# A change to a kernel

A Trainium2 kernel in Tile for eight cores. Each change is traced through the code before it is run; then its result is given, and at the end why.

## The inputs

From the reference program:

~~~python
D_MODEL = 2048
BATCH = 1
SEQ = 256
DEPTH = 1
GDN_HEADS = 8
GDN_DK = 128
GDN_DV = 128
GDN_CONV = 4
GDN_CHUNK = 64
FOX_HEADS = 8
FOX_DH = 128
FOX_BLOCK = 128
MEM_LEN = 256
MEM_HEADS = 4
MEM_DH = 256
D_FF = 4 * D_MODEL
N_BRANCH = 3
EPS = 1e-6
GDN_QK = GDN_HEADS * GDN_DK
GDN_V = GDN_HEADS * GDN_DV
GDN_QKV = 2 * GDN_QK + GDN_V
FOX_W = FOX_HEADS * FOX_DH
MEM_W = MEM_HEADS * MEM_DH
IN_SPLITS = (GDN_QKV, GDN_V, GDN_HEADS, GDN_HEADS, FOX_W, FOX_W, FOX_W, FOX_HEADS, MEM_W, N_BRANCH * D_MODEL)
D_IN = 2 * GDN_QK + 2 * GDN_V + 2 * GDN_HEADS + 3 * FOX_W + FOX_HEADS + MEM_W + N_BRANCH * D_MODEL
kernel_name = "hybrid_gdn_fox_memory_block"
_drawn_inputs = setup_float32
def setup_float32(seed: int = 0) -> dict:
    key = jax.random.key(0)
    ks = jax.random.split(key, 24)
    L, D = DEPTH, D_MODEL
    nrm = lambda k, shape, fan_in: jax.random.normal(k, shape, jnp.float32) * (fan_in ** -0.5)
    gain = lambda k, shape: 1.0 + 0.02 * jax.random.normal(k, shape, jnp.float32)
    a_log = jnp.log(jax.random.uniform(ks[5], (L, GDN_HEADS), jnp.float32, 1.0, 16.0))
    dt = jnp.exp(jax.random.uniform(ks[6], (L, GDN_HEADS), jnp.float32, np.log(1e-3), np.log(1e-1)))
    dt_bias = dt + jnp.log(-jnp.expm1(-dt))
    return {
        "x": jax.random.normal(ks[0], (BATCH, SEQ, D), jnp.float32),
        "mem": jax.random.normal(ks[1], (BATCH, MEM_LEN, D), jnp.float32),
        "g_mix": gain(ks[2], (L, D)),
        "w_in": nrm(ks[3], (L, D, D_IN), D),
        "conv_w": nrm(ks[4], (L, GDN_CONV, GDN_QKV), GDN_CONV),
        "a_log": a_log,
        "dt_bias": dt_bias,
        "gdn_norm_g": gain(ks[7], (L, GDN_DV)),
        "fox_b_f": jax.random.uniform(ks[8], (L, FOX_HEADS), jnp.float32, 1.0, 4.0),
        "fox_q_norm": gain(ks[9], (L, FOX_DH)),
        "fox_k_norm": gain(ks[10], (L, FOX_DH)),
        "g_mem": gain(ks[11], (L, D)),
        "w_mem_kv": nrm(ks[12], (L, D, 2 * MEM_W), D),
        "mem_q_norm": gain(ks[13], (L, MEM_DH)),
        "mem_k_norm": gain(ks[14], (L, MEM_DH)),
        "w_up_gdn": nrm(ks[15], (L, GDN_V, D), GDN_V),
        "w_up_fox": nrm(ks[16], (L, FOX_W, D), FOX_W),
        "w_up_mem": nrm(ks[17], (L, MEM_W, D), MEM_W),
        "w_out": nrm(ks[18], (L, D, D), D),
        "g_mlp": gain(ks[19], (L, D)),
        "w_ff1": nrm(ks[20], (L, D, D_FF), D),
        "w_ff2": nrm(ks[21], (L, D_FF, D), D_FF),
    }
def setup_float32(seed=0):
    import zlib
    import numpy as np
    out = dict(_drawn_inputs(seed))
    spreads = {}
    factors = {'g_mix': 4.197,
     'gdn_norm_g': 8.0,
     'fox_q_norm': 8.0,
     'fox_k_norm': 8.0,
     'g_mem': 8.0,
     'mem_q_norm': 8.0,
     'mem_k_norm': 8.0,
     'g_mlp': 3.354}
    for name, (base, spread) in spreads.items():
        noise = np.random.default_rng([zlib.crc32(name.encode()), seed]).standard_normal(out[name].shape)
        drawn = base * np.exp(spread * noise) if base else spread * noise
        out[name] = __import__('jax').numpy.asarray(drawn.astype(out[name].dtype))
    for name, factor in factors.items():
        out[name] = (out[name] * factor).astype(out[name].dtype)
    return out
def setup_inputs():
    return {k: jnp.asarray(v).astype(jnp.bfloat16) for k, v in setup_float32(0).items()}
~~~

## The kernel

This version passes the check below. Parts that the changes do not touch are left out, as marked.

~~~python
import numpy as np
import ml_dtypes
import concourse.bass as bass
from concourse import mybir
from concourse.replica_groups import get_hbm_peer
AF = mybir.ActivationFunctionType
ALU = mybir.AluOpType
AX = mybir.AxisListType
BF = mybir.dt.bfloat16
F32 = mybir.dt.float32
ALL = ("core_a", "core_b", "hbm")
EPS = 1e-6
def input_shard_spec():
    cols3 = (None, None, ALL)
    return {
        "g_mlp": (None, ALL),
        "a_log": (None, ALL), "dt_bias": (None, ALL), "fox_b_f": (None, ALL),
        "w_up_gdn": cols3, "w_up_fox": cols3, "w_up_mem": cols3,
        "w_out": cols3, "w_ff1": cols3,
        "w_ff2": (None, ALL, None),
    }
def _tables():
# ... lines 23 to 32 left out
    for l in range(7):
        w = 1 << l
        J, I = i[:, None], i[None, :]
        b[:, 3 + l] = (I // (2 * w) == J // (2 * w)) & ((I // w) % 2 == 1) & ((J // w) % 2 == 0)
    return f, b.astype(ml_dtypes.bfloat16)
def kernel(tc, ins, outs):
    nc = tc.nc
    V, S, G, T, D = nc.vector, nc.scalar, nc.gpsimd, nc.tensor, nc.sync
    out = outs[0]
    ftab_np, btab_np = _tables()
    ftab_d = nc.inline_tensor(ftab_np, name="ftab")
# ... lines 44 to 47 left out
    with tc.sbuf_pool(name="sb", bufs=1) as sb, tc.psum_pool(name="pb", bufs=3) as pb, \
            tc.psum_pool(name="pg", bufs=3) as pg, tc.psum_pool(name="po", bufs=2) as po:
        def st(shape, dt, name, **kw):
            return sb.tile(shape, dt, name=name, **kw)
        def big(name, shape=None, dt=F32):
            return pb.tile(shape or [128, 512], dt, name=name, tag="big")
        def chain(name, shape=None, dt=F32):
            return pg.tile(shape or [128, 512], dt, name=name, tag="chain")
        def small(name, shape=None, dt=F32):
            return po.tile(shape or [128, 512], dt, name=name, tag="small")
        loads = []
        def after(i, *prev):
            for p in prev:
                tc.add_manual_dep(i.ins, p.ins.name, dep_order, reason="order")
            return i
        win_n = [3]
        def row(*insts):
            for a, b in zip(insts, insts[1:]):
                after(b, a)
        def ld(out_, in_):
            i = D.dma_start(out=out_, in_=in_).ins
            if loads:
                tc.add_manual_dep(i, loads[-1].name, dep_order, reason="load order")
            if len(loads) >= 5:
                tc.add_manual_dep(i, loads[-win_n[0]].name, dep_sync, reason="load window")
            loads.append(i)
        class Order:
            def __init__(self, eng):
                self.eng, self.last = eng, []
            def __getattr__(self, op):
                f = getattr(self.eng, op)
                def run(*a, **k):
                    i = after(f(*a, **k), *self.last)
                    self.last = [i]
                    return i
                return run
# ... lines 84 to 90 left out
        def rows_of(src, r0, n, c0, w):
            return src[bass.ds(r0, n), bass.ds(c0, w)].rearrange("(a p) f -> p a f", p=128)
        win, wkv = ins["w_in"][0], ins["w_mem_kv"][0]
        btab = st([128, 10, 128], BF, "btab")
        ftab = st([128, 4, 128], F32, "ftab")
        ident = btab[:, 0, :]
# ... lines 97 to 123 left out
        for tt in range(2):
# ... lines 125 to 130 left out
        ld(Wqkv[:, :, 2, :], rows_of(win, mine, 1024, hp + 2048, 256))
        ld(ftab[:], ftab_d[:, :, :])
        ld(btab[:, 1:, :], btab_d[:, 1:, :])
        mt = st([128, 2, 1024], BF, "mt", tag="mt")
# ... lines 135 to 142 left out
        for tt in range(2):
# ... lines 144 to 152 left out
        def load_ff1(j, tag):
            t = st([128, 8, 1024], BF, f"W1{j}", tag=tag)
            for i in range(4):
                r0 = 1024 * j + 256 * i
                ld(t[:, 2 * i:2 * i + 2, :], ins["w_ff1"][0, r0:r0 + 256, :].rearrange("(a p) f -> p a f", p=128))
            return t
        OT = [None] + [st([128, 8, 256], BF, f"OT{b}", tag=f"ot{b}") for b in (1, 2)]
        OA = [st([128, 8, 128], BF, f"OA{h}", tag=f"oa{h}") for h in range(2)]
# ... lines 161 to 163 left out
        mR = st([128, 1024], F32, "mR", tag="mR")
        mvR = st([128, 258], F32, "mvR")
        YT = st([128, 2, 8, 256], BF, "YT")
        X2 = st([128, 2, 8, 256], BF, "X2")
        zvR = st([128, 2, 256], BF, "zvR")
        fR = st([128, 2, 256], F32, "fR", tag="fR")
        def collective(bufs, n):
            return tc.collective(replica_groups=[list(range(8))], shared_outs=[t[:] for t in bufs], sems=n)
        def gather(cc, sems, dst, src, a2a=False):
            sem = sems.pop(0)
            pat = dict(rearrange="R p S f -> S p R f") if a2a else dict(repeat="R p f -> S p R f")
            inc = cc.remote_dma_broadcast_einops(dst, src, remote_sem=sem, **pat)
            cc.wait_inc(sem, inc, acquire=[dst])
        sent = []
        def swap(cc, sems, pairs, ns=2500):
            use = [sems.pop(0) for _ in pairs]
            for arm in tc.SwitchCoreId([mybir.EngineType.Pool], n=128):
                p = get_hbm_peer(arm.pa)
                for sem, (dst, src) in zip(use, pairs):
                    sent[:] = [cc.remote_dma(dst, src, remote_sem=sem, pid=p.peer_pid, routing_id=p.peer_routing_id,
                                             dma_engine_mask=p.peer_dma_mask)]
            for sem, (dst, _) in zip(use, pairs):
                cc.wait_inc(sem, bin(p.peer_dma_mask).count("1"), acquire=[dst], expected_ns=ns)
        with collective([OT[1], OT[2], *OA, scR, kR, qvR, mR, mvR, zvR, fR, YT, X2], 15) as cc:
# ... lines 188 to 194 left out
            V.memset(cst[:, 4:8], 0.5)
            def powr(dst, src, scale, eps, e=-0.5):
                n = src.shape[-1]
                G.tensor_scalar(dst, src, scale, eps, op0=ALU.mult, op1=ALU.add)
                o = 0 if e < 0 else 4
                G.tensor_tensor(dst, dst, cst[:, o:o + n], op=ALU.pow)
            gx = st([128, 24], F32, "gx")
            warm = st([128, 512], BF, "warm", tag="ctv")
            V.memset(warm[:], 0.0)
            wp = small("wp")
            for _ in range(9):
                T.matmul(wp[:], lhsT=warm[:, 0:128], rhs=warm[:], start=True, stop=True)
            def gcols(src, dst, name):
                n = src.shape[0]
                ps = small("gp" + name, [128, n], BF)
                T.transpose(ps[:], src[:], btab[:n, 0, :n])
                V.tensor_copy(dst, ps[:])
            ev = [None, None, None]
            seq = []
            def transposed(src, dst, g0, name, first=(), dfirst=(), pool=chain, VE=V, SE=S):
                for i in range(2):
                    ps = pool(f"tp{name}{i}", [128, 4, 256], BF)
                    for kb in range(4):
                        for tt in range(2):
                            c = (4 * i + kb) * 128
                            ev[2] = after(T.transpose(ps[:, kb, tt * 128:tt * 128 + 128], src[:, tt, c:c + 128], ident), *first)
                    d = dst[:, 4 * i:4 * i + 4, :]
                    g = gx[:, g0 + 4 * i:g0 + 4 * i + 4]
                    for kb in range(4):
                        if kb % 2 == 0:
                            ev[0] = after(VE.tensor_scalar(d[:, kb, :], ps[:, kb, :], g[:, kb:kb + 1], None, op0=ALU.mult), *dfirst)
                        else:
                            ev[1] = SE.activation(d[:, kb, :], ps[:, kb, :], AF.Copy, scale=g[:, kb:kb + 1])
            XT = st([128, 16, 256], BF, "XT", tag="xT")
            gcols(rows[0], gx[:, 0:8], "a")
# ... lines 230 to 237 left out
            def proj_t(j, off, ps):
                mms = [T.matmul(ps[:, :256], lhsT=Wqkv[:, kb, j, bass.ds(off, 128)], rhs=XT[:, kb, :],
                                start=kb == 0, stop=kb == 7) for kb in range(8)]
                if pj:
                    after(mms[0], *pj)
                pj[:] = [mms[-1]]
                return ps
            def add_t(ps, rec):
                return T.matmul(ps, lhsT=ident, rhs=rec, start=False, stop=True, skip_group_check=True)
            sc = small("sc", [128, 2, 24])
            for tt in range(2):
                for kb in range(8):
# ... lines 250 to 252 left out
            swap(cc, sems, [(scR[:], scS[:])])
            cw = small("cw", [128, 3, 4], BF)
            for j in range(3):
                T.transpose(cw[:, j, :], rowc[:, j, :], btab[:4, 0, :4])
# ... lines 257 to 262 left out
            kS = st([128, 256], BF, "kS", tag="kS")
            S.copy(kS[:], proj_t(0, oth, chain("kP"))[:, :256])
            kps = proj_t(0, own, big("kps"))
            swap(cc, sems, [(kR[:], kS[:])])
# ... lines 267 to 273 left out
            S.activation(rst[:, 0:2], rst[:, 0:2], AF.Ln)
            rexp = S.activation(rst[:, 0:2], rst[:, 0:2], AF.Exp, scale=-0.5)
            rx, rm = rst[:, 0:2], rst[:, 2:4]
            qvS = st([128, 2, 256], BF, "qvS")
            S.copy(qvS[:, 0, :], proj_t(1, oth, chain("qP"))[:, :256])
            qps = proj_t(1, own, big("qps"))
            vcp = after(S.copy(qvS[:, 1, :], proj_t(2, oth, chain("vP"))[:, :256]), rexp)
            rbp = small("rbp", [128, 256])
            for tt in range(2):
                mm = T.matmul(rbp[:, tt * 128:tt * 128 + 128], lhsT=rst[:, tt:tt + 1].to_broadcast([128, 128]),
                              rhs=ftab[:, 0, :], start=True, stop=True)
                after(mm, *pj)
                pj[:] = [mm]
            vps = proj_t(2, own, big("vps"))
            swap(cc, sems, [(qvR[:], qvS[:])])
            H = {}
            def conv_silu(ps, j, name):
                cp = st([128, 260], BF, "cp" + name)
                G.memset(cp[:, 0:3], 0.0)
                cpi = V.tensor_tensor(cp[:, 3:259], ps[:, :256], rbc[:], op=ALU.mult)
                c = (big if name == "v" else chain)("cv" + name)
                for i in range(4):
                    mm = T.matmul(c[:, :256], lhsT=dw[:, 4 * j + i, :], rhs=cp[:, i:i + 256], start=i == 0, stop=i == 3)
                    mm0 = mm if i == 0 else mm0
                t = st([128, 256], F32, "ct" + name, tag="ct" + name)
                ta = after(S.activation(t[:], c[:, :256], AF.Tanh, scale=0.5), bt)
                o = st([128, 256], BF, "cs" + name, tag="cs" + name)
                oi = V.scalar_tensor_tensor(o[:], t[:], 1.0, c[:, :256], op0=ALU.add, op1=ALU.mult)
# ... lines 302 to 324 left out
            S.activation(ea[:], hbf[:, 0:1], AF.Exp)
            after(S.activation(ab[:], ab[:], AF.Exp, scale=-1.0), vcp)
            lnv = S.activation(ab[:], ab[:], AF.Ln, bias=1.0)
            V.scalar_tensor_tensor(sp[:], sp[:], 0.0, ab[:], op0=ALU.max, op1=ALU.add)
            gd = st([128, 2], F32, "gd")
            gdi = V.tensor_scalar(gd[:], sp[:, :, 0], ea[:], -1.0, op0=ALU.mult, op1=ALU.mult)
            spf = sp[:, :, 1]
            bt = after(S.activation(beta[:], sv[:, :, 0], AF.Tanh, scale=0.5), lnv)
            V.tensor_scalar(beta[:], beta[:], 0.5, 0.5, op0=ALU.mult, op1=ALU.add)
            after(add_t(kps[:, :256], kR[:]), *pj)
            k2 = conv_silu(kps, 1, "k")
            row(gdi, H["k"][0])
            Up = ftab[:, 1, :]
            gm = st([128, 2, 128], F32, "gm", tag="gm")
            for tt in range(2):
                gmi = after(V.tensor_scalar(gm[:, tt, :], ftab[:, 2, :], gd[:, tt:tt + 1], None, op0=ALU.mult), H["k"][0])
            MT = st([128, 8, 256], BF, "MT", tag="MT")
            gcols(rows[2], gx[:, 16:24], "m")
            transposed(mt, MT[:], 16, "m", [H["k"][2]], [gmi])
            aq = after(add_t(qps[:, :256], qvR[:, 0, :]), ev[2])
            dp = small("dp", [128, 3, 128])
            dp0 = T.matmul(dp[:, 0, :], lhsT=gm[:, 0, :], rhs=Up, start=True, stop=True)
            T.matmul(dp[:, 1, :], lhsT=gm[:, 1, :], rhs=Up, start=True, stop=True)
            T.matmul(dp[:, 2, :], lhsT=gm[:, 0, :], rhs=onesf[:], start=True, stop=False)
            dp3 = T.matmul(dp[:, 2, :], lhsT=gd[:, 1:2].to_broadcast([128, 128]), rhs=Up, start=False, stop=True)
            dte = st([128, 3, 128], F32, "dte")
# ... lines 351 to 364 left out
            for idx, a in ((0, k2), (2, q2)):
                sq = st([128, 256], BF, f"sq{idx}", tag=f"sq{idx}")
                sqi.append(S.activation(sq[:], a[:], AF.Square))
                nqk = small(f"nqk{idx}", [128, 2])
                for tt in range(2):
                    T.matmul(nqk[:, tt:tt + 1], lhsT=sq[:, tt * 128:tt * 128 + 128], rhs=ones[:, 0:1], start=True, stop=True)
                V.tensor_scalar(nq[:, idx:idx + 2], nqk[:], 4 * EPS, None, op0=ALU.add)
                if idx == 0:
                    V.reciprocal(r2b[:], nq[:, 0:2])
                    V.tensor_tensor(r2b[:], r2b[:], beta[:], op=ALU.mult)
                else:
                    V.tensor_scalar(eq[:], nq[:, 2:4], 128.0 * EPS, None, op0=ALU.mult)
                ps = chain(f"kk{idx}", [128, 3, 128])
                T.matmul(ps[:, 0, :], lhsT=k2[:, 0:128], rhs=a[:, 0:128], start=True, stop=True)
                T.matmul(ps[:, 1, :], lhsT=k2[:, 128:256], rhs=a[:, 128:256], start=True, stop=True)
                T.matmul(ps[:, 2, :], lhsT=k2[:, 0:128], rhs=a[:, 128:256], start=True, stop=True)
                prods.append(ps)
            kk, kq = prods
            CT = [st([128, 128], BF, f"CT{tt}") for tt in range(2)]
            for tt in range(2):
                cti = V.scalar_tensor_tensor(CT[tt][:], kk[:, tt, :], r2b[:, tt:tt + 1], dts[:, tt, :], op0=ALU.mult, op1=ALU.mult)
            BT = st([128, 128], BF, "BT")
            PT = st([128, 3, 128], BF, "PT")
# ... lines 388 to 392 left out
            for l in range(7):
                for tt in range(2):
                    m = st([128, 128], BF, f"Cm{l}{tt}")
                    (V if l < 3 else G).tensor_tensor(m[:], CT[tt][:], btab[:, 3 + l, :], op=ALU.mult)
                    Cm[l][tt] = m
            TA = [None, None]
            for tt in range(2):
                u0 = chain(f"u0{tt}", [128, 128], BF)
                T.transpose(u0[:], Cm[0][tt][:], ident)
                TA[tt] = st([128, 2, 128], BF, f"TA{tt}")
                V.tensor_tensor(TA[tt][:, 0, :], ident, u0[:], op=ALU.subtract)
                V.tensor_tensor(TA[tt][:, 1, :], ident, Cm[0][tt][:], op=ALU.subtract)
            for l in range(1, 7):
                for tt in range(2):
# ... lines 407 to 409 left out
                    U = st([128, 128], BF, f"U{l}{tt}", tag=f"U{tt}", bufs=2)
                    S.copy(U[:], ps[:, 2, :])
                    if l < 6:
                        T.matmul(ps[:, 0, :], lhsT=t[:, 1, :], rhs=U[:], start=True, stop=True)
                    T.matmul(ps[:, 1, :], lhsT=U[:], rhs=t[:, 1, :], start=True, stop=True)
                    n = st([128, 2, 128], BF, f"TN{l}{tt}", tag=f"TN{tt}", bufs=2)
                    lo = 0 if l < 6 else 1
                    V.tensor_tensor(n[:, lo:, :], t[:, lo:, :], ps[:, lo:2, :], op=ALU.subtract)
                    TA[tt] = n
            add_t(vps[:, :256], qvR[:, 1, :])
            v2 = conv_silu(vps, 2, "v")
            rinv = st([128, 2], F32, "rinv")
            powr(rinv[:], nq[:, 0:2], 0.25, 0.0, e=0.5)
            vtp = small("vtp", [128, 2, 128], BF)
            for tt in range(2):
                T.transpose(vtp[:, tt, :], v2[:, tt * 128:tt * 128 + 128], ident)
            Vr = st([128, 2, 128], BF, "Vr")
            for tt in range(2):
                V.tensor_scalar(Vr[:, tt, :], vtp[:, tt, :], rinv[:, tt:tt + 1], None, op0=ALU.mult)
            Z = st([128, 2, 128], BF, "Z")
# ... lines 430 to 442 left out
            V.tensor_scalar(gqk[:], gc[:, 1:2], gc[:, 2:3], 128.0 ** -0.5, op0=ALU.mult, op1=ALU.mult)
            gmm = st([128, 2], F32, "gmm")
            V.tensor_tensor(gmm[:], gc[:, 3:5], gc[:, 5:7], op=ALU.mult)
            V.tensor_scalar(gmm[:], gmm[:], 256.0 ** -0.5, None, op0=ALU.mult)
            mS = st([128, 1024], F32, "mS", tag="xt0")
            def proj_n(act, rhs, n, tt, ps, chained=True, first=True):
                for kb in range(8):
                    mm = T.matmul(ps[:, :n], lhsT=act[:, kb, tt * 128:tt * 128 + 128], rhs=rhs(kb), start=kb == 0 and first, stop=kb == 7,
                                  skip_group_check=not first)
                    if kb == 0 and seq:
                        after(mm, seq[0])
                if chained:
                    seq[:] = [mm]
                return ps
            for w, act in ((1, MT), (0, XT)):
# ... lines 458 to 460 left out
                d = mS[:, 512 * w:512 * w + 512]
                S.copy(d[:, 0:256], ps[:, 0:256])
                V.tensor_copy(d[:, 256:512], ps[:, 256:512])
            after(S.activation(junk[:], mt[:, 0, :], AF.Square, accum_out=mvS[:, 256:257]), sqi[1])
# ... lines 465 to 467 left out
            for tt in range(2):
                proj_n(MT, lambda kb: Wm[:, kb, 2, bass.ds(oth, 128)], 128, tt, ps[:, tt * 128:tt * 128 + 128])
            S.copy(mvS[:, 0:256], ps[:, 0:256])
            ps = big("mvO")
            for tt in range(2):
                proj_n(MT, lambda kb: Wm[:, kb, 2, bass.ds(own, 128)], 128, tt, ps[:, tt * 128:tt * 128 + 128])
            mvo = st([128, 256], F32, "mvo")
            V.tensor_copy(mvo[:], ps[:, 0:256])
            swap(cc, sems, [(mR[:], mS[:]), (mvR[:], mvS[:])])
            zvS = st([128, 2, 256], BF, "zvS")
            fS = st([128, 2, 256], F32, "fS", tag="mt")
            def pe(i):
                after(i, *seq)
                seq[:] = [i]
            def TM(*a, **k):
                pe(T.matmul(*a, **k))
            def TT(*a):
                pe(T.transpose(*a))
            def pool(i):
                after(i, *sent)
                sent[:] = [i]
            for js, dst, rec in ((0, fS, fR), (2, zvS, zvR)):
                ps = big(f"pP{js}")
                for tt in range(2):
                    c = slice(tt * 256, tt * 256 + 256)
                    proj_n(XT, lambda kb: Wz[:, kb, js:js + 2, bass.ds(oth, 128)], 256, tt, ps[:, c])
                    S.copy(dst[:, tt, :], ps[:, c])
                swap(cc, sems, [(rec[:], dst[:])])
            fO, zO = chain("fO"), chain("zO")
            for js, ps in ((0, fO), (2, zO)):
                for tt in range(2):
                    proj_n(XT, lambda kb: Wz[:, kb, js:js + 2, bass.ds(own, 128)], 256, tt, ps[:, tt * 256:tt * 256 + 256], first=tt == 0)
            VV, SS = Order(V), Order(S)
            def softmax(lg, n, name):
                mx = st([128, 1], F32, "mx" + name)
                VV.tensor_reduce(mx[:], lg, axis=AX.X, op=ALU.max, negate=True)
                e = st([128, n], F32, "e" + name, tag="ef1" if name[0] == "f" else "e" + name)
                sm = st([128, 1], F32, "sm" + name)
                SS.activation(e[:], lg, AF.Exp, bias=mx[:], accum_out=sm[:])
                VV.reciprocal(sm[:], sm[:])
                p = st([128, n], BF, "p" + name)
                VV.tensor_scalar(p[:], e[:], sm[:], None, op0=ALU.mult)
                return p
            gt = {}
            def gate(b, cb):
                ps = big(f"g{b}{cb}")
                for kb in range(16):
                    TM(ps[:, :256], lhsT=Wg[b][:, kb, cb * 128:cb * 128 + 128], rhs=XT[:, kb, :], start=kb == 0, stop=kb == 15)
                p = st([128, 256], F32, f"gp{b}{cb}", tag=("ctk", "ctq")[cb])
                VV.tensor_tensor(p[:], ps[:, :256], rbc[:], op=ALU.mult)
                t = st([128, 256], BF, f"gt{b}{cb}")
                SS.activation(t[:], p[:], AF.Tanh, scale=0.5)
                gt[b, cb] = t
            ost = st([128, 2], F32, "ost")
            orr = st([128, 2], F32, "orr")
            oas, ogs = [], []
            def delta_stat(tt):
                oa = chain(f"oa{tt}", [128, 128])
                if tt == 0:
                    TM(oa[:], lhsT=PT[:, 0, :], rhs=Z[:, 0, :], start=True, stop=True)
                else:
                    TM(oa[:], lhsT=PT[:, 2, :], rhs=Z[:, 0, :], start=True, stop=False)
                    TM(oa[:], lhsT=PT[:, 1, :], rhs=Z[:, 1, :], start=False, stop=True)
                oas.append(oa)
                c = slice(tt, tt + 1)
                SS.activation(junk[:, :128], oa[:], AF.Square, accum_out=ost[:, c])
                VV.scalar_tensor_tensor(ost[:, c], ost[:, c], 1.0 / 128, eq[:, c], op0=ALU.mult, op1=ALU.add)
                pool(G.tensor_tensor(orr[:, c], ost[:, c], cst[:, 0:1], op=ALU.pow))
            def delta_gate(tt):
                og = st([128, 128], BF, f"og{tt}")
                VV.scalar_tensor_tensor(og[:], oas[tt][:], orr[:, tt:tt + 1], zs[tt][:], op0=ALU.mult, op1=ALU.mult)
                ogs.append(og)
            def delta_out(tt):
                otp = chain(f"otp{tt}", [128, 128], BF)
                TT(otp[:], ogs[tt][:], ident)
                oaT = st([128, 128], BF, f"oaT{tt}")
                VV.tensor_scalar(oaT[:], otp[:], gc[:, 0:1], None, op0=ALU.mult)
                gather(cc, sems, OA[tt][:], oaT[:])
            mst = st([128, 4], F32, "mst")
            mraw = mS[:, 0:1024].rearrange("p (a f) -> p a f", a=4)
            VV.tensor_tensor(m2[:, 2:4], mvS[:, 256:258], mvR[:, 256:258], op=ALU.add)
            VV.tensor_scalar(m2[:, 2:4], m2[:, 2:4], 1.0 / 2048, EPS, op0=ALU.mult, op1=ALU.add)
            VV.tensor_scalar(em[:, 2:4], m2[:, 2:4], EPS, None, op0=ALU.mult)
            for w in (1, 0):
                d = slice(512 * w, 512 * w + 512)
                VV.tensor_tensor(mraw[:, 2 * w:2 * w + 2, :].rearrange("p a f -> p (a f)"), mS[:, d], mR[:, d], op=ALU.add)
                for tt in range(2):
                    SS.activation(junk[:, :256], mraw[:, 2 * w + tt, :], AF.Square, accum_out=mst[:, 2 * w + tt:2 * w + tt + 1])
            mr = st([128, 4], F32, "mr")
            VV.scalar_tensor_tensor(mr[:], mst[:], 1.0 / 256, em[:], op0=ALU.mult, op1=ALU.add)
            pool(G.tensor_tensor(mr[:], mr[:], cst[:, 0:4], op=ALU.pow))
            gcols(rows[1], gx[:, 8:16], "b")
            transposed(xt[1], XT[:, 8:16, :], 8, "x1", seq, pool=big, VE=VV, SE=SS)
            seq[:] = [ev[2]]
            fp = small("fp", [128, 3, 128])
            TM(fp[:, 0, :], lhsT=spf[:, 0:1].to_broadcast([128, 128]), rhs=Up, start=True, stop=True)
            TM(fp[:, 2, :], lhsT=spf[:, 0:1].to_broadcast([128, 128]), rhs=onesf[:], start=True, stop=False)
            TM(fp[:, 2, :], lhsT=spf[:, 1:2].to_broadcast([128, 128]), rhs=Up, start=False, stop=True)
            fb = st([128, 3, 128], F32, "fb")
            VV.tensor_tensor(fb[:, 0, :], fp[:, 0, :], ftab[:, 3, :], op=ALU.add)
            VV.tensor_copy(fb[:, 1, :], fp[:, 0, :])
            VV.tensor_tensor(fb[:, 2, :], fp[:, 2, :], ftab[:, 3, :], op=ALU.add)
            for tt in range(2):
                pe(add_t(zO[:, tt * 256:tt * 256 + 256], zvR[:, tt, :]))
            delta_stat(0)
            fst = st([128, 2, 2], F32, "fst")
            fraw = []
            for tt in range(2):
                f = st([128, 256], F32, f"fqk{tt}")
                VV.tensor_tensor(f[:], fO[:, tt * 256:tt * 256 + 256], fR[:, tt, :], op=ALU.add)
                fraw.append(f)
                for j in range(2):
                    SS.activation(junk[:, :128], f[:, 128 * j:128 * j + 128], AF.Square, accum_out=fst[:, tt, j:j + 1])
            fr = st([128, 2, 2], F32, "fr")
            VV.scalar_tensor_tensor(fr[:], fst[:], 1.0 / 128, em[:, 0:2].unsqueeze(2).to_broadcast([128, 2, 2]),
                                   op0=ALU.mult, op1=ALU.add)
            pool(G.tensor_tensor(fr[:].rearrange("p a b -> p (a b)"), fr[:].rearrange("p a b -> p (a b)"), cst[:, 0:4], op=ALU.pow))
            mT = []
            for w in range(2):
                tp = small(f"mtp{w}", [128, 2, 256], BF)
                for tt in range(2):
                    n = st([128, 256], BF, f"mn{w}{tt}", tag="mn", bufs=2)
                    VV.tensor_scalar(n[:], mraw[:, 2 * w + tt, :], mr[:, 2 * w + tt:2 * w + tt + 1], None, op0=ALU.mult)
                    for h in range(2):
                        TT(tp[:, h, tt * 128:tt * 128 + 128], n[:, h * 128:h * 128 + 128], ident)
                t = st([128, 2, 256], BF, f"mT{w}")
                if w == 0:
                    for h in range(2):
                        VV.tensor_scalar(t[:, h, :], tp[:, h, :], gmm[:, h:h + 1], None, op0=ALU.mult)
                else:
                    SS.copy(t[:], tp[:])
                mT.append(t)
            delta_stat(1)
            pool(G.tensor_tensor(rm, m2[:, 2:4], cst[:, 0:2], op=ALU.pow))
            gate(2, 0)
            zs, Vf = [], []
            for tt in range(2):
                ps = zO[:, tt * 256:tt * 256 + 256]
                t = st([128, 128], F32, f"zt{tt}")
                SS.activation(t[:], ps[:, 0:128], AF.Tanh, scale=hr[:, tt, :])
                z = st([128, 128], F32, f"zz{tt}")
                VV.tensor_scalar(z[:], ps[:, 0:128], hr[:, tt, :], None, op0=ALU.mult)
                VV.scalar_tensor_tensor(z[:], t[:], 1.0, z[:], op0=ALU.add, op1=ALU.mult)
                zs.append(z)
                v = st([128, 128], BF, f"Vf{tt}")
                SS.activation(v[:], ps[:, 128:256], AF.Copy, scale=rx[:, tt:tt + 1])
                Vf.append(v)
            delta_gate(0)
            delta_gate(1)
            lps = []
            for tt in range(2):
                lp = small(f"mlp{tt}", [128, 256])
                for h in range(2):
                    TM(lp[:], lhsT=mT[0][:, h, tt * 128:tt * 128 + 128], rhs=mT[1][:, h, :], start=h == 0, stop=h == 1)
                lps.append(lp)
            gate(2, 1)
            fns = []
            for tt in range(2):
                fn = st([128, 2, 128], BF, f"fn{tt}")
                for j in range(2):
                    VV.tensor_scalar(fn[:, j, :], fraw[tt][:, 128 * j:128 * j + 128], fr[:, tt, j:j + 1], None, op0=ALU.mult)
                fns.append(fn)
            delta_out(0)
            delta_out(1)
            mps = [softmax(lps[tt][:], 256, f"m{tt}") for tt in range(2)]
            ftp = small("ftp", [128, 2, 256], BF)
            for tt in range(2):
                for j in range(2):
                    TT(ftp[:, j, tt * 128:tt * 128 + 128], fns[tt][:, j, :], ident)
            fqT = st([128, 256], BF, "fqT", tag="fqT")
            fkT = st([128, 256], BF, "fkT", tag="fkT")
            VV.tensor_scalar(fqT[:], ftp[:, 0, :], gqk[:], None, op0=ALU.mult)
            SS.copy(fkT[:], ftp[:, 1, :])
            gate(0, 0)
            mpp = small("mpp", [128, 2, 256], BF)
            for tt in range(2):
                for kt in range(2):
                    TT(mpp[:, kt, tt * 128:tt * 128 + 128], mps[tt][:, kt * 128:kt * 128 + 128], ident)
            mPT = st([128, 2, 256], BF, "mPT")
            VV.tensor_copy(mPT[:], mpp[:])
            Vm = []
            va = st([128, 256], F32, "va", tag="gm")
            VV.tensor_tensor(va[:], mvo[:], mvR[:, 0:256], op=ALU.add)
            for tt in range(2):
                v = st([128, 128], BF, f"Vm{tt}")
                SS.activation(v[:], va[:, tt * 128:tt * 128 + 128], AF.Copy, scale=rm[:, tt:tt + 1])
                Vm.append(v)
            lp2 = small("lp", [128, 3, 128])
            fps = []
            for tt in range(2):
                n = 128 * (tt + 1)
                lp = lp2[:, tt:2 * tt + 1, :].rearrange("p a f -> p (a f)")
                TM(lp, lhsT=fqT[:, tt * 128:tt * 128 + 128], rhs=fkT[:, :n], start=True, stop=True)
                lg = st([128, n], F32, f"lg{tt}")
                VV.tensor_tensor(lg[:], lp, fb[:, tt:2 * tt + 1, :].rearrange("p a f -> p (a f)"), op=ALU.add)
                fps.append(softmax(lg[:], n, f"f{tt}"))
            gate(0, 1)
            mo = small("mo", [128, 256])
            for kt in range(2):
                TM(mo[:], lhsT=Vm[kt][:], rhs=mPT[:, kt, :], start=kt == 0, stop=kt == 1)
            omT = st([128, 256], BF, "omT")
            SS.copy(omT[:], mo[:])
            gather(cc, sems, OT[2][:], omT[:])
            gate(1, 0)
            ptp = small("ptp", [128, 3, 128], BF)
            for tt in range(2):
                for kt in range(tt + 1):
                    TT(ptp[:, tt + kt, :], fps[tt][:, kt * 128:kt * 128 + 128], ident)
            fPT = st([128, 3, 128], BF, "fPT")
            VV.tensor_copy(fPT[:], ptp[:])
            fo = small("fo", [128, 256])
            TM(fo[:, 0:128], lhsT=Vf[0][:], rhs=fPT[:, 0, :], start=True, stop=True)
            TM(fo[:, 128:256], lhsT=Vf[0][:], rhs=fPT[:, 1, :], start=True, stop=False)
            TM(fo[:, 128:256], lhsT=Vf[1][:], rhs=fPT[:, 2, :], start=False, stop=True)
            obT = st([128, 256], BF, "obT", tag="obT")
            SS.copy(obT[:], fo[:])
            gather(cc, sems, OT[1][:], obT[:])
            xraw = st([128, 2, 256], BF, "xraw")
            xps = small("xrp", [128, 2, 256], BF)
            for kb in range(2):
                for tt in range(2):
                    TT(xps[:, kb, tt * 128:tt * 128 + 128], xs[:, tt, kb * 128:kb * 128 + 128], ident)
            SS.copy(xraw[:], xps[:])
            gate(1, 1)
            win_n[0] = 2
            Wut = st([128, 24, 256], BF, "Wut", tag="wm")
            Wu = [Wut[:, 8 * b:8 * b + 8, :] for b in range(3)]
            for b, k in ((2, "w_up_mem"), (0, "w_up_gdn"), (1, "w_up_fox")):
                ld(Wu[b], ins[k][0].rearrange("(a p) f -> p a f", p=128))
            Wo = st([128, 16, 256], BF, "Wo", tag="wo")
            for i in range(2):
                ld(Wo[:, 8 * i:8 * i + 8, :], ins["w_out"][0, 1024 * i:1024 * i + 1024, :].rearrange("(a p) f -> p a f", p=128))
            W1 = [load_ff1(0, "wa"), load_ff1(1, "wz")]
            W2 = []
            for j in range(4):
                t = st([128, 2, 2048], BF, f"W2{j}", tag=("f1", "f2", "f0", "wm")[j])
                for i in range(2):
                    ld(t[:, i, :], ins["w_ff2"][0, 256 * j + 128 * i:256 * j + 128 * i + 128, :])
                W2.append(t)
            acc, tmp = [], []
            for h in range(2):
                acc.append(st([128, 2, 128], F32, f"ya{h}", tag=("ctk", "ctv")[h]))
                tmp.append(st([128, 2, 128], F32, f"yt{h}", tag=("ctq", "gm")[h]))
            for b, h in ((2, 0), (0, 0), (1, 0), (2, 1), (0, 1), (1, 1)):
                hs = slice(h * 128, h * 128 + 128)
                ps = big(f"u{b}{h}")
                for cb in range(2):
                    for k in range(8):
                        T.matmul(ps[:, cb * 128:cb * 128 + 128], lhsT=Wu[b][:, k, cb * 128:cb * 128 + 128],
                                 rhs=OT[b][:, k, hs] if b else OA[h][:, k, :], start=k == 0, stop=k == 7)
                for cb in range(2):
                    V.scalar_tensor_tensor((acc if b == 2 else tmp)[h][:, cb, :], gt[b, cb][:, hs], 1.0,
                                           ps[:, cb * 128:cb * 128 + 128], op0=ALU.add, op1=ALU.mult)
                if b == 0:
                    V.tensor_tensor(acc[h][:], acc[h][:], tmp[h][:], op=ALU.add)
                if b == 1:
                    yb = st([128, 2, 128], BF, f"yb{h}", tag=("csk", "csq")[h])
                    V.tensor_tensor(yb[:], acc[h][:], tmp[h][:], op=ALU.add)
                    gather(cc, sems, YT[:, h], yb[:].rearrange("p a f -> p (a f)"))
            x2 = st([128, 2, 2, 128], F32, "x2", tag="mt")
            sqp = small("sqp", [128, 2])
            for h in range(2):
                ps = big(f"wo{h}")
                for cb in range(2):
                    for kb in range(16):
                        T.matmul(ps[:, cb * 128:cb * 128 + 128], lhsT=Wo[:, kb, cb * 128:cb * 128 + 128],
                                 rhs=YT[:, h, kb // 2, (kb % 2) * 128:(kb % 2) * 128 + 128], start=kb == 0, stop=kb == 15)
                V.scalar_tensor_tensor(x2[:, h, :, :], ps[:, :256].rearrange("p (a f) -> p a f", a=2), 0.5,
                                       xraw[:, :, h * 128:h * 128 + 128], op0=ALU.mult, op1=ALU.add)
# ... lines 737 to 747 left out
        PR = st([128, 8, 8, 64], BF, "PR", tag="wo")
        FO = [st([128, 8, n], BF, f"FO{i}", tag=("ot1", "MT", "ot2", "xt1", "zvR")[i]) for i, n in enumerate((128, 128, 128, 64, 64))]
        with collective([SQr, PR, *FO], 14) as cc:
# ... lines 751 to 757 left out
            for h in range(2):
                xp = small(f"x2p{h}", [128, 256])
                for cb in range(2):
                    T.transpose(xp[:, cb * 128:cb * 128 + 128], x2[:, h, cb, :], ftab[:, 0, :])
                V.tensor_copy(x2n[:, h, :], xp[:])
            HT = [st([128, 8, 128], BF, f"HT{h}", tag=f"oa{h}") for h in range(2)]
# ... lines 764 to 777 left out
            def reduce(h, c, first):
                P = PR[:, h * 4 + c]
                s = st([128, 64], F32, f"sm{h}{c}", tag="sm", bufs=2)
                after(V.tensor_reduce(s[:], P.rearrange("p r f -> p f r"), axis=AX.X, op=ALU.add), first)
                return V.scalar_tensor_tensor(fin[h][:, c, :], s[:], rr2[:, h:h + 1], x2n[:, h, c * 64:c * 64 + 64], op0=ALU.mult, op1=ALU.add)
            def store(h, lo, hi, F):
                gather(cc, sems, F[:], fin[h][:, lo:hi, :].rearrange("p c f -> p (c f)"))
                D.dma_start(out=orows[h, :, :, lo * 64:hi * 64], in_=F[:])
            steps = [(h, c) for h in range(2) for c in range(4)]
            done = None
            for n, (h, c) in enumerate(steps):
                pbf = st([128, 8, 64], BF, f"pbf{h}{c}", tag=("ef1", "em0", "em1")[n % 3])
                def ff2(ps, s0, s1):
                    for j in range(8):
                        rhs = W2[j // 2][:, j % 2, :].rearrange("p (s c f) -> p s c f", s=8, c=4)[:, s0:s1, c, :]
                        T.matmul(ps, lhsT=HT[h][:, j, :], rhs=rhs, start=j == 0, stop=j == 7)
                if n < 7:
                    ps = big(f"f2{h}{c}")
                    ff2(ps[:], 0, 8)
                    S.copy(pbf[:, 0:4, :].rearrange("p a f -> p (a f)"), ps[:, 0:256])
                    cv = V.tensor_copy(pbf[:, 4:8, :].rearrange("p a f -> p (a f)"), ps[:, 256:512])
                else:
                    for i in range(2):
                        ps = (big if i else small)(f"f2{h}{c}{i}")
                        ff2(ps[:, 0:256], 4 * i, 4 * i + 4)
                        d = pbf[:, 4 * i:4 * i + 4, :].rearrange("p a f -> p (a f)")
                        if i:
                            cv = V.tensor_copy(d, ps[:, 0:256])
                        else:
                            S.copy(d, ps[:, 0:256])
                if done is not None:
                    after(cv, done)
# ... lines 810 to 818 left out
~~~

## The check

Each version is built for the chip and then run in the instruction-level simulator with its race detector on. The run must end, and the outputs must be finite and agree with the reference within bounds. A version can fail by a data race, a semaphore race, a deadlock, NaN or inf, wrong values, a read of memory that it has not written, or a refusal by the build. The simulator fills memory that was never written with NaN and refuses most reads of bytes that still belong to an earlier tile. Tile gives a tile its slot at its first write; tiles of one tag take their slots in the order in which the code first writes them, while other ready work may be reordered; a deadlock over slots is found when the kernel is built.

## Change 1, to the kernel above

~~~diff
--- before.py
+++ after.py
@@ -556,20 +556,41 @@
             mr = st([128, 4], F32, "mr")
             VV.scalar_tensor_tensor(mr[:], mst[:], 1.0 / 256, em[:], op0=ALU.mult, op1=ALU.add)
             pool(G.tensor_tensor(mr[:], mr[:], cst[:, 0:4], op=ALU.pow))
+            mns = []
+            for i in range(4):
+                n = st([128, 256], BF, f"mn{i}")
+                VV.tensor_scalar(n[:], mraw[:, i, :], mr[:, i:i + 1], None, op0=ALU.mult)
+                mns.append(n)
             gcols(rows[1], gx[:, 8:16], "b")
             transposed(xt[1], XT[:, 8:16, :], 8, "x1", seq, pool=big, VE=VV, SE=SS)
             seq[:] = [ev[2]]
+            mT = []
+            for w in range(2):
+                tp = small(f"mtp{w}", [128, 2, 256], BF)
+                for tt in range(2):
+                    n = mns[2 * w + tt]
+                    for h in range(2):
+                        TT(tp[:, h, tt * 128:tt * 128 + 128], n[:, h * 128:h * 128 + 128], ident)
+                t = st([128, 2, 256], BF, f"mT{w}")
+                if w == 0:
+                    for h in range(2):
+                        VV.tensor_scalar(t[:, h, :], tp[:, h, :], gmm[:, h:h + 1], None, op0=ALU.mult)
+                else:
+                    SS.copy(t[:], tp[:])
+                mT.append(t)
             fp = small("fp", [128, 3, 128])
             TM(fp[:, 0, :], lhsT=spf[:, 0:1].to_broadcast([128, 128]), rhs=Up, start=True, stop=True)
             TM(fp[:, 2, :], lhsT=spf[:, 0:1].to_broadcast([128, 128]), rhs=onesf[:], start=True, stop=False)
             TM(fp[:, 2, :], lhsT=spf[:, 1:2].to_broadcast([128, 128]), rhs=Up, start=False, stop=True)
-            fb = st([128, 3, 128], F32, "fb")
-            VV.tensor_tensor(fb[:, 0, :], fp[:, 0, :], ftab[:, 3, :], op=ALU.add)
-            VV.tensor_copy(fb[:, 1, :], fp[:, 0, :])
-            VV.tensor_tensor(fb[:, 2, :], fp[:, 2, :], ftab[:, 3, :], op=ALU.add)
             for tt in range(2):
                 pe(add_t(zO[:, tt * 256:tt * 256 + 256], zvR[:, tt, :]))
             delta_stat(0)
+            lps = []
+            for tt in range(2):
+                lp = small(f"mlp{tt}", [128, 256])
+                for h in range(2):
+                    TM(lp[:], lhsT=mT[0][:, h, tt * 128:tt * 128 + 128], rhs=mT[1][:, h, :], start=h == 0, stop=h == 1)
+                lps.append(lp)
             fst = st([128, 2, 2], F32, "fst")
             fraw = []
             for tt in range(2):
@@ -582,24 +603,12 @@
             VV.scalar_tensor_tensor(fr[:], fst[:], 1.0 / 128, em[:, 0:2].unsqueeze(2).to_broadcast([128, 2, 2]),
                                    op0=ALU.mult, op1=ALU.add)
             pool(G.tensor_tensor(fr[:].rearrange("p a b -> p (a b)"), fr[:].rearrange("p a b -> p (a b)"), cst[:, 0:4], op=ALU.pow))
-            mT = []
-            for w in range(2):
-                tp = small(f"mtp{w}", [128, 2, 256], BF)
-                for tt in range(2):
-                    n = st([128, 256], BF, f"mn{w}{tt}", tag="mn", bufs=2)
-                    VV.tensor_scalar(n[:], mraw[:, 2 * w + tt, :], mr[:, 2 * w + tt:2 * w + tt + 1], None, op0=ALU.mult)
-                    for h in range(2):
-                        TT(tp[:, h, tt * 128:tt * 128 + 128], n[:, h * 128:h * 128 + 128], ident)
-                t = st([128, 2, 256], BF, f"mT{w}")
-                if w == 0:
-                    for h in range(2):
-                        VV.tensor_scalar(t[:, h, :], tp[:, h, :], gmm[:, h:h + 1], None, op0=ALU.mult)
-                else:
-                    SS.copy(t[:], tp[:])
-                mT.append(t)
             delta_stat(1)
             pool(G.tensor_tensor(rm, m2[:, 2:4], cst[:, 0:2], op=ALU.pow))
-            gate(2, 0)
+            fb = st([128, 3, 128], F32, "fb")
+            VV.tensor_tensor(fb[:, 0, :], fp[:, 0, :], ftab[:, 3, :], op=ALU.add)
+            VV.tensor_copy(fb[:, 1, :], fp[:, 0, :])
+            VV.tensor_tensor(fb[:, 2, :], fp[:, 2, :], ftab[:, 3, :], op=ALU.add)
             zs, Vf = [], []
             for tt in range(2):
                 ps = zO[:, tt * 256:tt * 256 + 256]
@@ -612,24 +621,17 @@
                 v = st([128, 128], BF, f"Vf{tt}")
                 SS.activation(v[:], ps[:, 128:256], AF.Copy, scale=rx[:, tt:tt + 1])
                 Vf.append(v)
-            delta_gate(0)
-            delta_gate(1)
-            lps = []
-            for tt in range(2):
-                lp = small(f"mlp{tt}", [128, 256])
-                for h in range(2):
-                    TM(lp[:], lhsT=mT[0][:, h, tt * 128:tt * 128 + 128], rhs=mT[1][:, h, :], start=h == 0, stop=h == 1)
-                lps.append(lp)
-            gate(2, 1)
             fns = []
             for tt in range(2):
                 fn = st([128, 2, 128], BF, f"fn{tt}")
                 for j in range(2):
                     VV.tensor_scalar(fn[:, j, :], fraw[tt][:, 128 * j:128 * j + 128], fr[:, tt, j:j + 1], None, op0=ALU.mult)
                 fns.append(fn)
-            delta_out(0)
-            delta_out(1)
+            delta_gate(0)
+            delta_gate(1)
             mps = [softmax(lps[tt][:], 256, f"m{tt}") for tt in range(2)]
+            gate(2, 0)
+            gate(2, 1)
             ftp = small("ftp", [128, 2, 256], BF)
             for tt in range(2):
                 for j in range(2):
@@ -638,20 +640,8 @@
             fkT = st([128, 256], BF, "fkT", tag="fkT")
             VV.tensor_scalar(fqT[:], ftp[:, 0, :], gqk[:], None, op0=ALU.mult)
             SS.copy(fkT[:], ftp[:, 1, :])
-            gate(0, 0)
-            mpp = small("mpp", [128, 2, 256], BF)
-            for tt in range(2):
-                for kt in range(2):
-                    TT(mpp[:, kt, tt * 128:tt * 128 + 128], mps[tt][:, kt * 128:kt * 128 + 128], ident)
-            mPT = st([128, 2, 256], BF, "mPT")
-            VV.tensor_copy(mPT[:], mpp[:])
-            Vm = []
-            va = st([128, 256], F32, "va", tag="gm")
-            VV.tensor_tensor(va[:], mvo[:], mvR[:, 0:256], op=ALU.add)
-            for tt in range(2):
-                v = st([128, 128], BF, f"Vm{tt}")
-                SS.activation(v[:], va[:, tt * 128:tt * 128 + 128], AF.Copy, scale=rm[:, tt:tt + 1])
-                Vm.append(v)
+            delta_out(0)
+            delta_out(1)
             lp2 = small("lp", [128, 3, 128])
             fps = []
             for tt in range(2):
@@ -661,20 +651,33 @@
                 lg = st([128, n], F32, f"lg{tt}")
                 VV.tensor_tensor(lg[:], lp, fb[:, tt:2 * tt + 1, :].rearrange("p a f -> p (a f)"), op=ALU.add)
                 fps.append(softmax(lg[:], n, f"f{tt}"))
-            gate(0, 1)
+            mpp = small("mpp", [128, 2, 256], BF)
+            for tt in range(2):
+                for kt in range(2):
+                    TT(mpp[:, kt, tt * 128:tt * 128 + 128], mps[tt][:, kt * 128:kt * 128 + 128], ident)
+            mPT = st([128, 2, 256], BF, "mPT")
+            VV.tensor_copy(mPT[:], mpp[:])
+            gate(0, 0)
+            Vm = []
+            va = st([128, 256], F32, "va", tag="gm")
+            VV.tensor_tensor(va[:], mvo[:], mvR[:, 0:256], op=ALU.add)
+            for tt in range(2):
+                v = st([128, 128], BF, f"Vm{tt}")
+                SS.activation(v[:], va[:, tt * 128:tt * 128 + 128], AF.Copy, scale=rm[:, tt:tt + 1])
+                Vm.append(v)
             mo = small("mo", [128, 256])
             for kt in range(2):
                 TM(mo[:], lhsT=Vm[kt][:], rhs=mPT[:, kt, :], start=kt == 0, stop=kt == 1)
             omT = st([128, 256], BF, "omT")
             SS.copy(omT[:], mo[:])
             gather(cc, sems, OT[2][:], omT[:])
-            gate(1, 0)
             ptp = small("ptp", [128, 3, 128], BF)
             for tt in range(2):
                 for kt in range(tt + 1):
                     TT(ptp[:, tt + kt, :], fps[tt][:, kt * 128:kt * 128 + 128], ident)
             fPT = st([128, 3, 128], BF, "fPT")
             VV.tensor_copy(fPT[:], ptp[:])
+            gate(0, 1)
             fo = small("fo", [128, 256])
             TM(fo[:, 0:128], lhsT=Vf[0][:], rhs=fPT[:, 0, :], start=True, stop=True)
             TM(fo[:, 128:256], lhsT=Vf[0][:], rhs=fPT[:, 1, :], start=True, stop=False)
@@ -688,6 +691,7 @@
                 for tt in range(2):
                     TT(xps[:, kb, tt * 128:tt * 128 + 128], xs[:, tt, kb * 128:kb * 128 + 128], ident)
             SS.copy(xraw[:], xps[:])
+            gate(1, 0)
             gate(1, 1)
             win_n[0] = 2
             Wut = st([128, 24, 256], BF, "Wut", tag="wm")
~~~

### Trace

1. Hunks, in order.
 - After `mr`: four tiles `mn0..mn3` ([128, 256] bf16, own tags) are written on `VV`. They replace `tag="mn", bufs=2`.
 - After `transposed(xt[1], ...)`: the `mT` block (`mtp0`, `mtp1`, pool `small`) moves ahead of `fp`.
 - `fb`, the reader of `fp`, moves from right after `fp` to after `delta_stat(1)`.
 - The `mlp0`/`mlp1` logits (pool `small`) move up, between `delta_stat(0)` and `fst`.
 - `gate(2, 0)` and `gate(2, 1)` move after the memory softmax; `fns` goes before `delta_gate`.
 - `delta_out` moves after `fkT`; `lp2` and its softmaxes go before `mpp`; `gate(0, 0)`, `gate(0, 1)` and `gate(1, 0)` move later.

2. `mn` tiles. `VV.tensor_scalar(n[:], mraw[:, i, :], mr[:, i:i + 1], ...)` reads `mr` after the `pow` on `G`, and `mraw` columns 0..3 were all written in the `for w in (1, 0)` loop. Index `mns[2 * w + tt]` gives 0, 1, 2, 3, the same data as before. SBUF growth is 4 x 512 − 2 x 512 = 1024 bytes per partition; the total cannot be formed from the printed lines. The operands are SBUF only with an fp32 [128, 1] scalar, which is legal.

3. `small` slots. `po` has `bufs=2` and every `small` tile carries `tag="small"`, so two are live at once. First-write order is now: `gpb`, `mtp0`, `mtp1`, `fp`, `mlp0`, `mlp1`, `ftp`, `lp`, `mpp`, `mo`, ... A tile frees its slot after its last accessor.
 - `mtp0`: last read by the two `VV.tensor_scalar(t[:, h, :], tp[:, h, :], ...)`, already issued in order.
 - `mtp1`: last read by `SS.copy(t[:], tp[:])`. Neither waits for anything later.
 - `fp` takes the slot of `mtp0`, and `mlp0` that of `mtp1`.

4. Question: which slot can `mlp1` take? The holders are `fp` and `mlp0`.
 - `mlp0` is read by `softmax(lps[0][:], ...)`, which is issued after `delta_gate(1)`.
 - `fp` is read only by the three `fb` lines on `VV`, now after `delta_stat(1)`.
 So `mlp1` needs `fb[:, 2, :]` to finish, or else the still later softmax.

5. Question: can `fb` run before `mlp1` is written? `VV = Order(V)`, where `i = after(f(*a, **k), *self.last)` chains each operation behind the preceding one. `fb[:, 0, :]` therefore follows `VV.scalar_tensor_tensor(ost[:, c], ost[:, c], ...)` of `delta_stat(1)`. That reads `ost[:, 1:2]`, written by `SS.activation(junk[:, :128], oa[:], AF.Square, accum_out=ost[:, c])`, which reads `oa1`. `oa1` is written by `TM(oa[:], lhsT=PT[:, 2, :], ...)` and a second `TM`.

6. `TM` calls `pe`, which does `after(i, *seq)` and `seq[:] = [i]`. Issue order through `seq` is: three `fp` products, two `add_t` on `zO`, `oa0`, two on `mlp0`, two on `mlp1`, then the two on `oa1`. So the first product of `oa1` follows the last of `mlp1`. The ring is: `mlp1` first write → release of `fp` → `fb` → `ost` of tt=1 → Square of `oa1` → `oa1` product → `mlp1` product. Every link is a data dependency, an explicit order edge, or the slot limit.

7. Could another schedule escape? Reordering applies to ready work only, and both the `seq` and `Order` edges are manual dependencies. The alternative slot, that of `mlp0`, is released by a `VV` reduction and an `SS` Exp; the reduction is behind `fb` in the same `VV` chain. No other `small` bank exists. In the old order the `fb` lines stood directly after `fp`, so `fp` was free before the logits; that placement is gone.

8. `chain`: three slots hold `fO`, `zO`, `oa0`; `oa1` needs `fO` released. The `fraw` adds on `VV` stand before `delta_stat(1)`'s `VV` line and need only `fO` and `fR`, so no ring arises there.

9. Remaining moves. The `gather` calls keep their sequence `OA0`, `OA1`, `OT2`, `OT1`, so `sems.pop(0)` hands out the same semaphores. `fns` reads `fr` and `fraw`, written earlier. `gate` calls keep the order (2,0), (2,1), (0,0), (0,1), (1,0), (1,1), so tags `ctk`/`ctq` cycle as before, and all `gt` are written before the `acc` loop.

10. One fault was found, present on every schedule: three tiles of `small` (`fp`, `mlp0`, `mlp1`) must be live in two slots, and the reader that would free one sits behind work chained after the third. The forecast is a deadlock over slots, found as the kernel is built and so before any value is computed.

Verdict before the run: it deadlocks (chance of passing: 3 in 100).

### Result

The version deadlocked.

~~~text
concourse.bass_interp.DeadlockException: Deadlock detected!
Tile mlp1_1795 (needed by I-1796, InstMatmult from kernel.py::483) is waiting for a slot of tag 'small' of pool 'po' (bufs=2); all of that tag's slots are held by fp_1781, mlp0_1792.
Tile W20_2089 (needed by I-2090, InstDMACopy from kernel.py::68) is waiting for a slot of tag 'f1' of pool 'sb' (bufs=1); all of that tag's slots are held by Wg1_171.
If the tiles on a line above must be live at the same time, raise bufs= for their tag or give some of them another tag.
Core 0, ins I-1797, InstMatmult from kernel.py::483 deadlocked waiting for instruction I-1796, InstMatmult from kernel.py::483 to start in instruction I-1797
Core 0, ins I-1811, InstMatmult from kernel.py::483 deadlocked waiting for instruction I-1797, InstMatmult from kernel.py::483 to start in instruction I-1811
Core 0, ins I-1813, InstActivation from kernel.py::80 deadlocked waiting for instruction I-1812, InstMatmult from kernel.py::483 to complete in instruction I-1813
Core 0, ins I-1814, InstTensorScalarPtr from kernel.py::80 deadlocked waiting for instruction I-1813, InstActivation from kernel.py::80 to complete in instruction I-1814
Core 0, ins I-1815, InstTensorTensor from kernel.py::535 deadlocked waiting for instruction I-1814, InstTensorScalarPtr from kernel.py::80 to complete in instruction I-1815
Core 0, ins I-1816, InstTensorTensor from kernel.py::607 deadlocked waiting for instruction I-1815, InstTensorTensor from kernel.py::535 to start in instruction I-1816
Core 0, ins I-1818, InstTensorTensor from kernel.py::80 deadlocked waiting for instruction I-1814, InstTensorScalarPtr from kernel.py::80 to start in instruction I-1818
Core 0, ins I-1820, InstTensorTensor from kernel.py::80 deadlocked wa
~~~

## Trying a fix

Step 6 found this ring. `mlp1_1795` is the third tile, with `fp_1781` and `mlp0_1792` holding `small`; I-1797, I-1811, I-1813, I-1814 and I-1818 follow its links. `fb` must precede `delta_stat(1)`; placed just before it, `fb` still stays behind `fr`. `W20_2089` merely follows from unreached gates.

~~~diff
--- before.py
+++ after.py
@@ -604,10 +604,10 @@
                                    op0=ALU.mult, op1=ALU.add)
             pool(G.tensor_tensor(fr[:].rearrange("p a b -> p (a b)"), fr[:].rearrange("p a b -> p (a b)"), cst[:, 0:4], op=ALU.pow))
-            delta_stat(1)
-            pool(G.tensor_tensor(rm, m2[:, 2:4], cst[:, 0:2], op=ALU.pow))
             fb = st([128, 3, 128], F32, "fb")
             VV.tensor_tensor(fb[:, 0, :], fp[:, 0, :], ftab[:, 3, :], op=ALU.add)
             VV.tensor_copy(fb[:, 1, :], fp[:, 0, :])
             VV.tensor_tensor(fb[:, 2, :], fp[:, 2, :], ftab[:, 3, :], op=ALU.add)
+            delta_stat(1)
+            pool(G.tensor_tensor(rm, m2[:, 2:4], cst[:, 0:2], op=ALU.pow))
             zs, Vf = [], []
             for tt in range(2):
~~~

The `VV` work ahead of `fb` now needs only `oa0`, `fO` and `fR`, none of which waits for `mlp1`, so `fp` is released and `oa1` follows. `mlp1` now waits for the peer's `fR`, whose send precedes the logits. Later `small` and `chain` tiles find readers issued before them. No tile is added; the change's own 1024 bytes and the left-out lines remain small risks. Chance of passing: 90 in 100.

The patched version passed the check.

The run confirms that the ring is gone and that no other fault stops this version in the check; it was not run on a chip. The patch cures the fault for the check. Two overreaches: "`fb` must precede `delta_stat(1)`" holds here, with the logits above it, their softmaxes below it, `fb` on `VV`, and `fp`, `mlp0` and `mlp1` in the two `small` slots; and "needs only `oa0`, `fO` and `fR`" omits `fst` and `em`, read by `fr`. It makes `mlp1` wait for `fR`; right after `fp` would avoid that.

## Why change 1 failed

A tile of a full tag waits until one of the tiles that hold its slots has had its last use, so the last uses of the holders may not all be ordered behind work that follows the waiting tile. The rule rests on `bufs=2`, `pe` and `Order`. Before the change the `fb` lines stood directly after `fp`, and the logits came after `delta_stat(1)`. That `W20` waits on a reader in the unreached gates is only likely, since the lines that allocate `Wg` are left out.

On a chip. The build stops while the instructions are being ordered, so no program exists and nothing reaches a chip.

The trace in hindsight. Steps 4 to 7 found the slot and closed the ring, and the message bears them out.

One side remark is false. Step 8 says the `fraw` adds "need only `fO` and `fR`". They go through `VV`, so they also follow the `ost` update of `delta_stat(0)`; that depends on `oa0`, which precedes `mlp0` in `seq`, so step 8's conclusion stands. The patched version leans on the same fact, because its `fb` lines follow those adds.

Recounted and correct: 1024 bytes of `mn` growth, two `small` slots, three `chain` slots, three `fp` products, one `oa0` product, and two each for `mlp0`, `mlp1` and `oa1`. The result settles the question of step 7: no reordering escaped the ring. Steps 4 to 7 rest on printed lines.

To carry over. When a tile's last reader is moved later, or the first write of another tile of its tag is moved ahead of that reader, count the same-tag tiles live at once against `bufs`. If a tile finds the tag full, follow what each holder's last use waits for, by data and by manual order. It is a ring only if every holder's last use waits for the tile that needs the slot.
